# A change to a kernel

A Trainium2 kernel in Tile. Each change is traced through the code before it is run; then its result is given, and at the end why.

## The inputs

From the reference program:

~~~python
D_MODEL = 1024
BATCH = 1
SEQ = 1024
DEPTH = 2
N_MIXERS = 2
RMS_EPS = 1e-6
LN_EPS = 1e-5
GMLP_EXPAND = 2
GMLP_WIDTH = GMLP_EXPAND * D_MODEL
GMLP_CHUNK = 128
GMLP_GROUPS = 8
GMLP_GROUP_WIDTH = GMLP_WIDTH // GMLP_GROUPS
HEAD_DIM = 64
HEADS_PER_GROUP = D_MODEL // HEAD_DIM
DILATED_GROUPS = ((128, 1), (512, 4), (2048, 16))
N_DIL_GROUPS = len(DILATED_GROUPS)
ATTN_WIDTH = HEADS_PER_GROUP * HEAD_DIM
ATTN_BLOCK = 128
ROPE_THETA = 10000.0
N_A_LAYERS = (DEPTH + 1) // 2
N_B_LAYERS = DEPTH // 2
kernel_name = "hybrid_gmlp_dilated_attn_trunk"
_drawn_inputs = setup_inputs
def setup_inputs(seed: int = 0) -> dict:
    key = jax.random.key(seed)
    ks = jax.random.split(key, 12)
    D = D_MODEL
    x = jax.random.normal(ks[0], (BATCH, SEQ, D), jnp.float32)
    norm_pre = 1.0 + 0.05 * jax.random.normal(ks[1], (DEPTH, D), jnp.float32)
    norm_post = 1.0 + 0.05 * jax.random.normal(ks[2], (DEPTH, D), jnp.float32)
    a_w_in = jax.random.normal(ks[3], (N_A_LAYERS, D, 3 * GMLP_WIDTH), jnp.float32) * D ** -0.5
    a_ln_g = 1.0 + 0.05 * jax.random.normal(ks[4], (N_A_LAYERS, GMLP_WIDTH), jnp.float32)
    a_ln_b = 0.02 * jax.random.normal(ks[5], (N_A_LAYERS, GMLP_WIDTH), jnp.float32)
    a_w_s = jax.random.normal(ks[6], (N_A_LAYERS, GMLP_GROUPS, GMLP_CHUNK, GMLP_CHUNK), jnp.float32) * GMLP_CHUNK ** -0.5
    a_b_s = 1.0 + 0.1 * jax.random.normal(ks[7], (N_A_LAYERS, GMLP_GROUPS, GMLP_CHUNK), jnp.float32)
    a_w_out = jax.random.normal(ks[8], (N_A_LAYERS, GMLP_WIDTH, D), jnp.float32) * GMLP_WIDTH ** -0.5
    b_w_in = jax.random.normal(ks[9], (N_B_LAYERS, D, N_DIL_GROUPS * 3 * ATTN_WIDTH + ATTN_WIDTH), jnp.float32) * D ** -0.5
    b_w_out = jax.random.normal(ks[10], (N_B_LAYERS, ATTN_WIDTH, D), jnp.float32) * ATTN_WIDTH ** -0.5
    return {"x": x, "norm_pre": norm_pre, "norm_post": norm_post,
            "a_w_in": a_w_in, "a_ln_g": a_ln_g, "a_ln_b": a_ln_b, "a_w_s": a_w_s,
            "a_b_s": a_b_s, "a_w_out": a_w_out, "b_w_in": b_w_in, "b_w_out": b_w_out}
def setup_inputs(seed=0):
    import zlib
    import numpy as np
    out = dict(_drawn_inputs(seed))
    spreads = {}
    factors = {'a_ln_b': 5.168}
    for name, (base, spread) in spreads.items():
        noise = np.random.default_rng([zlib.crc32(name.encode()), seed]).standard_normal(out[name].shape)
        drawn = base * np.exp(spread * noise) if base else spread * noise
        out[name] = __import__('jax').numpy.asarray(drawn.astype(out[name].dtype))
    for name, factor in factors.items():
        out[name] = (out[name] * factor).astype(out[name].dtype)
    return out
~~~

## The kernel

This version passes the check below.

~~~python
from collections import deque
from contextlib import ExitStack
from itertools import chain
import concourse.bass as bass
import concourse.tile as tile
from concourse import mybir
from concourse._compat import with_exitstack
from concourse.masks import make_identity
F32 = mybir.dt.float32
F32R = mybir.dt.float32r
AF = mybir.ActivationFunctionType
ALU = mybir.AluOpType
P = 128
T = 1024
D = 1024
NT = T // P
NK = D // P
GW = 2048
NG = 8
HD = 64
RATE = 0.125
WAIT = 16
SOON = 300
SLOW = 4
RATE2 = 1.0
RATE3 = 0.16
RMS_EPS = 1e-6
LN_EPS = 1e-5
@with_exitstack
def trunk_kernel(
    ctx: ExitStack,
    tc: tile.TileContext,
    x: bass.AP,
    gpre: bass.AP,
    gpost: bass.AP,
    wv: bass.AP,
    wuz: bass.AP,
    lng: bass.AP,
    lnb: bass.AP,
    wst: bass.AP,
    bsp: bass.AP,
    woa: bass.AP,
    wb: bass.AP,
    wob: bass.AP,
    cosd: bass.AP,
    sind: bass.AP,
    maskd: bass.AP,
    mask2d: bass.AP,
    out: bass.AP,
):
    nc = tc.nc
    const = ctx.enter_context(tc.tile_pool(name="const", bufs=1))
    hpool = ctx.enter_context(tc.tile_pool(name="hpool", bufs=1))
    wp = ctx.enter_context(tc.tile_pool(name="wp", bufs=1))
    dram = ctx.enter_context(tc.tile_pool(name="dram", bufs=1, space=bass.MemoryType.DRAM))
    ps = ctx.enter_context(tc.tile_pool(name="ps", bufs=1, space=bass.MemoryType.PSUM))
    ident = const.tile([P, P], F32, name="ident")
    make_identity(nc, ident)
    nhalf = const.tile([P, 8], F32, name="nhalf")
    nc.vector.memset(nhalf, -0.5)
    x1d = dram.tile([T, D], F32, name="x1d")
    vd = [dram.tile([T, 256], F32, name=f"vd{g}") for g in range(NG)]
    yad = [dram.tile([P, T], F32, name=f"yad{c}") for c in range(16)]
    ybd = [dram.tile([P, T], F32, name=f"ybd{c}") for c in range(6)]
    od = [[[dram.tile([P, T], F32, name=f"od{q}_{pr}_{g}") for g in range(3)] for pr in range(2)] for q in range(4)]
    sd = [[dram.tile([T, 12], F32, name=f"sd{q}_{pr}") for pr in range(2)] for q in range(4)]
    wd = [[dram.tile([3, 2, T], F32, name=f"wd{q}_{pr}") for pr in range(2)] for q in range(4)]
    PSB = {"mm": 3, "s": 2, "t": 2, "o": 1}
    def psum(tag, shape, name):
        return ps.tile(shape, F32, tag=tag, bufs=PSB[tag], name=name)
    def mm3(pso, l_hi, l_lo, r_hi, r_lo, start, stop, chained=False):
        nc.tensor.matmul(out=pso, lhsT=l_hi, rhs=r_hi, start=start, stop=False, skip_group_check=chained)
        nc.tensor.matmul(out=pso, lhsT=l_hi, rhs=r_lo, start=False, stop=False, skip_group_check=chained)
        nc.tensor.matmul(out=pso, lhsT=l_lo, rhs=r_hi, start=False, stop=stop, skip_group_check=chained)
    def add(out, a, b, eng=None):
        (eng or nc.vector).tensor_tensor(out=out, in0=a, in1=b, op=ALU.add)
    def sub(out, a, b, eng=None):
        (eng or nc.vector).tensor_tensor(out=out, in0=a, in1=b, op=ALU.subtract)
    def mul(out, a, b, eng=None):
        (eng or nc.vector).tensor_tensor(out=out, in0=a, in1=b, op=ALU.mult)
    def split(hi, lo, src, lo_eng=None):
        nc.scalar.copy(out=hi, in_=src)
        sub(lo, src, hi.bitcast(F32), lo_eng)
    def rstd_of(pool, sq, name, given=None):
        ms = pool.tile([P, 1], F32, tag="ms", name=f"ms_{name}", bufs=4) if pool else given[:, 0:1]
        add(ms, sq[:, 0:1], sq[:, 1:2])
        nc.vector.tensor_scalar(out=ms, in0=ms, scalar1=1.0 / D, scalar2=RMS_EPS, op0=ALU.mult, op1=ALU.add)
        r = pool.tile([P, 1], F32, tag="rstd", name=f"rstd_{name}", bufs=4) if pool else given[:, 1:2]
        nc.gpsimd.tensor_tensor(out=r, in0=ms, in1=nhalf[:, 0:1], op=ALU.pow)
        return r
    def squares(pool, sq, dh, src, name, junk=None):
        if junk is None:
            junk = pool.tile([P, 512], F32, tag="junk", bufs=1, name=f"jk_{name}_{dh}")
        nc.scalar.activation(out=junk, in_=src, func=AF.Square, accum_out=sq[:, dh:dh + 1])
    def new_ops(name, which=range(1, 8), ops=None):
        his, los = ops or ({}, {})
        for i in which:
            his[i] = hpool.tile([P, 4, 512], F32R, tag=f"ohi{i}", name=f"{name}_hi{i}")
            los[i] = hpool.tile([P, 4, 512], F32R, tag=f"olo{i}", name=f"{name}_lo{i}")
        return his, los
    flip = [0]
    def put_op(ops, i, a, t, name):
        flip[0] ^= 1
        pt = psum("s" if flip[0] else "t", [P, 4, P], f"pt_{name}_{i}")
        for j in range(4):
            nc.tensor.transpose(out=pt[:, j, :], in_=a[:, j * P:(j + 1) * P], identity=ident)
        split(ops[0][i][:, :, t * P:(t + 1) * P], ops[1][i][:, :, t * P:(t + 1) * P], pt)
    def put_top(ops, h0, t, name):
        put_op(ops, 1, h0[:, 0:512], t, name)
        put_op(ops, 2, h0[:, 512:1024], t, name)
    def put_rest(pool, ops, h0, h1, t, name, first):
        a11, a12, a21, a22 = h0[:, 0:512], h0[:, 512:1024], h1[:, 0:512], h1[:, 512:1024]
        s1 = pool.tile([P, 512], F32, tag="sums", bufs=2, name=f"sums_{name}")
        add(s1, a21, a22)
        sub(a21, a11, a21, first)
        sub(a11, s1, a11, nc.gpsimd)
        sub(a12, a12, a11, nc.gpsimd)
        for i, a in ((4, a22), (5, s1), (7, a21), (6, a11), (3, a12)):
            put_op(ops, i, a, t, name)
    HALVES = (slice(0, 512), slice(512, 1024))
    def norm_rows(pool, h, xt, gb, name):
        sq = pool.tile([P, 2], F32, tag="sqn", name=f"sqn_{name}", bufs=4)
        for dh in range(2):
            squares(pool, sq, dh, xt[:, HALVES[dh]], name)
        r = rstd_of(pool, sq, name)
        for hs_ in HALVES:
            nc.vector.scalar_tensor_tensor(out=h[:, hs_], in0=xt[:, hs_], scalar=r, in1=gb[:, hs_], op0=ALU.mult, op1=ALU.mult)
    def wtile(pool, tag, shape, dt, name):
        return pool.tile(shape, dt, tag=tag, bufs=WBUF[id(pool)][tag], name=name)
    WBUF = {id(wp): {"wraw": 5, "wt": 3, "whi": 4, "wlo": 4}}
    class Right:
        def __init__(self, pool, src, shape, name):
            self.pool, self.src, self.shape, self.name = pool, src, shape, name
            self.b, self.raws, self.ops = {}, {}, {}
        def load(self):
            for j in (0, 2, 1, 3):
                self.b[j] = wtile(self.pool, "wraw", self.shape, F32, f"wb{j}_{self.name}")
                nc.sync.dma_start(out=self.b[j], in_=self.src(j))
        def only(self, i):
            j = {1: 0, 2: 2}[i]
            self.raws = {i: wtile(self.pool, "wraw", self.shape, F32, f"we{j}_{self.name}")}
            nc.sync.dma_start(out=self.raws[i], in_=self.src(j))
            self.get(i)
        def sums(self):
            b11, b12, b21, b22 = (self.b[j] for j in range(4))
            t1, t2, t4 = (wtile(self.pool, "wt", self.shape, F32, f"wt{j}_{self.name}") for j in (1, 2, 4))
            sub(t1, b12, b11, nc.gpsimd)
            sub(t2, b22, t1, nc.gpsimd)
            sub(b12, b22, b12, nc.gpsimd)
            sub(t4, b21, t2, nc.gpsimd)
            self.raws = {1: b11, 6: t2, 2: b21, 7: b12, 5: t1, 4: t4, 3: b22}
        def get(self, i):
            hi = wtile(self.pool, "whi", self.shape, F32R, f"whi{i}_{self.name}")
            lo = wtile(self.pool, "wlo", self.shape, F32R, f"wlo{i}_{self.name}")
            split(hi, lo, self.raws[i])
            self.ops[i] = (hi, lo)
    class Chunk:
        def __init__(self, name, tags, new, rights, product, consume, out=lambda th, ct: None, done=None, hooks=None):
            self.name, self.tags, self.new, self.rights = name, tags, new, rights
            self.product, self.consume, self.out, self.done = product, consume, out, done
            self.hooks = hooks or {}
            self.J = range(len(tags) // 3)
            self.loaded, self.ready = False, set()
        def load(self):
            if not self.loaded:
                self.loaded = True
                for w in self.rights:
                    w.load()
                for w in self.rights:
                    w.sums()
        def early(self, i):
            self.ready.add(i)
            for w in self.rights:
                w.only(i)
        def prep(self, i):
            if i not in self.ready:
                self.load()
                self.ready.add(i)
                for w in self.rights:
                    w.get(i)
        def banks(self, n):
            k = len(self.J)
            return [psum(t, [P, 512], f"p{n}{j}_{self.name}") for j, t in enumerate(self.tags[n * k:n * k + k])]
        def news(self, nm):
            return [self.new(f"{nm}_{j}_{self.name}") for j in self.J]
        def each(self, f, *lists):
            for j in self.J:
                f(*(x[j] for x in lists))
        def copied(self, nm, p):
            c = self.news(nm)
            self.each(lambda o, a: nc.scalar.copy(out=o, in_=a), c, p)
            return c
        def run(self, i):
            if i == 1:
                self.pb = self.banks(0)
            elif i == 2:
                self.pa = self.banks(1)
            elif i == 5:
                self.pc = self.banks(2)
            p = self.pa if i == 2 else self.pc if i in (5, 3) else self.pb
            yield from self.product(self, i, p, i in (1, 2, 5))
            if i == 1:
                self.s1 = self.copied("s1", p)
            elif i == 2:
                c = self.out(0, 0) or self.s1
                self.each(add, c, p, self.s1)
                self.consume(0, 0, c)
            elif i == 6:
                self.x1 = self.copied("x1", p)
            elif i == 7:
                x2 = self.copied("x2", p)
                c = self.out(1, 1) or x2
                self.each(add, c, self.pc, x2)
                self.consume(1, 1, c)
            elif i == 4:
                c = self.out(1, 0)
                if c:
                    self.each(lambda o, a: nc.scalar.copy(out=o, in_=a), c, p)
                self.consume(1, 0, c or p)
            elif i == 3:
                c = self.out(0, 1) or self.x1
                self.each(add, c, p, self.x1)
                self.consume(0, 1, c)
                if self.done:
                    self.done()
            if i in self.hooks:
                self.hooks[i]()
    def in_turn(chunks, early=False, banks=5):
        out, n = [], 0
        if early:
            a, b = chunks[:2]
            out = [(a, 1), (a, 2), (b, 1), (b, 2), (a, 6), (a, 5), (a, 7), (b, 6), (a, 4)]
            out += [(a, 3), (b, 5), (b, 7)] if banks == 3 else [(b, 5), (a, 3), (b, 7)]
            n = 2
        for c, last in zip(chunks[n:], [chunks[n - 1] if n else None, *chunks[n:]]):
            if banks == 3:
                out += [(c, 1), (last, 4), (last, 3), (c, 6), (c, 2), (c, 5), (c, 7)]
            else:
                out += [(c, 1), (last, 4), (c, 2), (last, 3), (c, 6), (c, 5), (c, 7)]
        out += [(chunks[-1], 4), (chunks[-1], 3)]
        return [(c, i) for c, i in out if c]
    def pipeline(tasks, ahead, then=()):
        full = [*tasks, *then]
        at = 0
        for n, (c, i) in enumerate(tasks):
            while at < min(len(full), n + ahead + 1):
                full[at][0].prep(full[at][1])
                at += 1
            for d, _ in full[at:at + 2]:
                d.load()
            yield from c.run(i)
    def proj_t(src, ops, new, name, consume, tags=("mm",) * 3, **more):
        w = Right(wp, lambda j: src[:, j], [P, 4, P], name)
        def product(chunk, i, pp, first):
            whi, wlo = w.ops[i]
            for k in range(4):
                mm3(pp[0], whi[:, k, :], wlo[:, k, :], ops[0][i][:, k, :], ops[1][i][:, k, :], first and k == 0, k == 3, True)
                yield
        if "out" in more:
            out = more.pop("out")
            more["out"] = lambda th, ct: [out(th, ct)]
        return Chunk(name, tags, new, [w], product, lambda th, ct, a: consume(th, ct, a[0]), **more)
    def run(gen):
        for _ in gen:
            pass
    actx = ExitStack()
    stp = actx.enter_context(tc.tile_pool(name="stp", bufs=1, reuse_waits="tile"))
    stats = stp.tile([P, NT, NG, 6], F32, name="stats")
    mv = stp.tile([P, NT, 2], F32, name="mv")
    lrs = stp.tile([P, NT], F32, name="lrs")
    lms = stp.tile([P, NT], F32, name="lms")
    aops = new_ops("a", (1, 2))
    with ExitStack() as vctx:
        vp = vctx.enter_context(tc.tile_pool(name="vp", bufs=1, reuse_waits="tile"))
        WBUF[id(vp)] = {"wraw": 4, "wt": 3, "whi": 3, "wlo": 3}
        sp = vctx.enter_context(tc.tile_pool(name="sp", bufs=1, reuse_waits="tile"))
        gb = sp.tile([P, D], F32, name="gb")
        row = {}
        a11 = sp.tile([P, 4, 512], F32, name="a11")
        def stand_in(tag, name):
            return hpool.tile([P, 4, 512], F32, tag=tag, name=name)
        a12, a21, a22 = stand_in("olo3", "a12"), stand_in("olo7", "a21"), stand_in("ohi3", "a22")
        kept = [[a11, a12], [a21, a22]]
        squared = stand_in("ohi6", "squared")
        def newv(n):
            return vp.tile([P, 512], F32, tag="vu", bufs=11, name=f"v_{n}")
        def fast(out, a, b, op):
            nc.vector.scalar_tensor_tensor(out=out, in0=a, scalar=1.0, in1=b, op0=ALU.mult, op1=op)
        def load_row(t):
            row[t] = sp.tile([P, D], F32, tag="row", bufs=4, name=f"row{t}")
            nc.sync.dma_start(out=row[t], in_=x[t * P:(t + 1) * P, :])
        def norm_row(t):
            sq = sp.tile([P, 2], F32, tag="sq", bufs=4, name=f"sqa_{t}")
            junk = squared[:, t % 2 * 2:t % 2 * 2 + 2, :].rearrange("p a b -> p (a b)")
            nc.scalar.activation(out=junk, in_=row[t], func=AF.Square, accum_out=sq[:, 0:1])
            nc.vector.tensor_scalar(out=sq[:, 0:1], in0=sq[:, 0:1], scalar1=1.0 / D, scalar2=RMS_EPS, op0=ALU.mult, op1=ALU.add)
            nc.gpsimd.tensor_tensor(out=sq[:, 1:2], in0=sq[:, 0:1], in1=nhalf[:, 0:1], op=ALU.pow)
            for hs_ in HALVES:
                nc.vector.scalar_tensor_tensor(out=row[t][:, hs_], in0=row[t][:, hs_], scalar=sq[:, 1:2], in1=gb[:, hs_], op0=ALU.mult, op1=ALU.mult)
        def turn_row(t):
            th, ts = t // 4, slice(t % 4 * P, t % 4 * P + P)
            for ch in range(2):
                pt = psum("t", [P, 4, P], f"pta_{t}_{ch}")
                for j in range(4):
                    nc.tensor.transpose(out=pt[:, j, :], in_=row[t][:, (4 * ch + j) * P:(4 * ch + j + 1) * P], identity=ident)
                if th == 0:
                    hi, lo = (aops[n][1 + ch][:, :, ts] for n in range(2))
                    nc.scalar.copy(out=hi, in_=pt)
                    fast(lo, pt, hi.bitcast(F32), ALU.subtract)
                nc.scalar.copy(out=kept[th][ch][:, :, ts], in_=pt)
        def put(i, src, eng=None):
            new_ops("a", (i,), aops)
            for j in range(4):
                hi, lo = aops[0][i][:, j, :], aops[1][i][:, j, :]
                nc.scalar.copy(out=hi, in_=src[:, j, :])
                if eng:
                    sub(lo, src[:, j, :], hi.bitcast(F32), eng)
                else:
                    fast(lo, src[:, j, :], hi.bitcast(F32), ALU.subtract)
        def v_weights(cv):
            return [Right(pool, lambda j, kh=kh: wv[cv, kh, :, j], [P, 2, 256], f"v{cv}{kh}") for kh, pool in enumerate((wp, vp))]
        def v_chunk(cv):
            wk = v_weights(cv)
            def product(chunk, i, pp, first):
                for j in range(2):
                    for jj in range(2):
                        ts = slice((2 * j + jj) * P, (2 * j + jj + 1) * P)
                        for k in range(4):
                            whi, wlo = wk[k // 2].ops[i]
                            mm3(pp[j][:, jj * 256:jj * 256 + 256], aops[0][i][:, k, ts], aops[1][i][:, k, ts], whi[:, k % 2, :], wlo[:, k % 2, :], first and jj == k == 0, k == 3, True)
                return ()
            def consume(th, nh, aps):
                g = 2 * cv + nh
                for j in range(2):
                    o = newv(f"c10_{j}_v{cv}") if (th, nh) == (1, 0) else aps[j]
                    nc.scalar.activation(out=o, in_=aps[j], func=AF.Gelu)
                    for jj in range(2):
                        t = 4 * th + 2 * j + jj
                        nc.vector.bn_stats(out=stats[:, t, g, :], in_=o[:, jj * 256:jj * 256 + 256])
                    r0 = (4 * th + 2 * j) * P
                    nc.sync.dma_start(out=vd[g][r0:r0 + 2 * P, :].rearrange("(b p) c -> p b c", p=P), in_=o.rearrange("p (b c) -> p b c", c=256))
            return Chunk(f"v{cv}", ("mm", "o" if cv % 2 else "mm", "s", "s", *(("s", "s") if cv == 1 else ("t", "t"))), newv, wk, product, consume)
        vs = [v_chunk(cv) for cv in range(4)]
        a, b, c, d = vs
        load_row(0)
        nc.sync.dma_start(out=gb, in_=gpre[0].partition_broadcast(P))
        a.early(1)
        load_row(1)
        load_row(2)
        b.early(1)
        load_row(3)
        for t in range(4):
            norm_row(t)
            turn_row(t)
        a.early(2)
        b.early(2)
        for t in range(4, NT):
            load_row(t)
        run(a.run(1))
        run(b.run(1))
        for t in range(4, NT):
            norm_row(t)
            turn_row(t)
        run(a.run(2))
        run(b.run(2))
        s1, s2, s3 = stand_in("ohi7", "s1"), stand_in("ohi4", "s2"), stand_in("olo4", "s3")
        def each(op, out, l, r):
            for j in range(4):
                fast(out[:, j, :], l[:, j, :], r[:, j, :], op)
        rest = [(a, 5), (a, 6), (a, 7), (b, 5), (b, 6), (a, 4), (a, 3), (b, 7), (c, 1), (b, 4), (b, 3)]
        rest += [(c, i) for i in (2, 6, 5, 7)]
        rest += [(d, 1), (c, 4), (d, 2), (c, 3)] + [(d, i) for i in (6, 5, 7, 4, 3)]
        a.prep(5)
        each(ALU.add, s1, a21, a22)
        put(5, s1)
        a.prep(6)
        each(ALU.subtract, s2, s1, a11)
        put(6, s2)
        each(ALU.subtract, s3, a11, a21)
        a.prep(7)
        put(7, s3)
        run(pipeline(rest[:2], 1, rest[2:]))
        each(ALU.subtract, a11, a12, s2)
        run(pipeline(rest[2:4], 1, rest[4:]))
        put(4, a22, nc.gpsimd)
        put(3, a11)
        run(pipeline(rest[4:], 1))
    for t in range(NT):
        nc.vector.bn_aggr(out=mv[:, t, :], in_=stats[:, t, :, :])
    nc.vector.tensor_scalar(out=lms, in0=mv[:, :, 1], scalar1=LN_EPS, scalar2=None, op0=ALU.add)
    nc.gpsimd.tensor_tensor(out=lrs, in0=lms, in1=nhalf, op=ALU.pow)
    yp = actx.enter_context(tc.tile_pool(name="yp", bufs=1, reuse_waits="tile"))
    with ExitStack() as uctx:
        ap = uctx.enter_context(tc.tile_pool(name="ap", bufs=1, reuse_waits="tile"))
        def newa(n):
            return ap.tile([P, 512], F32, tag="u", bufs=13, name=f"a_{n}")
        AT = ("mm", "t", "mm")
        def uz_chunks(g):
            us, got = {}, {}
            def fetch():
                v = ap.tile([P, NT, 256], F32, tag="v", bufs=2, name=f"v{g}")
                nc.sync.dma_start(out=v, in_=vd[g].rearrange("(b p) c -> p b c", p=P))
                lgb = ap.tile([P, 256], F32, tag="lgb", bufs=2, name=f"lgb{g}")
                lbb = ap.tile([P, 256], F32, tag="lbb", bufs=2, name=f"lbb{g}")
                nc.sync.dma_start(out=lgb, in_=lng[g].partition_broadcast(P))
                nc.sync.dma_start(out=lbb, in_=lnb[g].partition_broadcast(P))
                ws = ap.tile([P, P], F32, tag="ws", bufs=2, name=f"ws{g}")
                nc.sync.dma_start(out=ws, in_=wst[g])
                nc.gpsimd.affine_select(out=ws, in_=ws, pattern=[[1, P]], compare_op=ALU.is_ge, fill=0.0, base=0, channel_multiplier=-1)
                bb = ap.tile([P, P], F32, tag="bb", bufs=2, name=f"bb{g}")
                nc.sync.dma_start(out=bb, in_=bsp[g].partition_broadcast(P))
                got.update(v=v, lgb=lgb, lbb=lbb, ws=ws, bb=bb)
            def normalise():
                v = got["v"]
                for t in range(NT):
                    nc.vector.tensor_scalar(out=v[:, t, :], in0=v[:, t, :], scalar1=mv[:, t, 0:1], scalar2=lrs[:, t:t + 1], op0=ALU.subtract, op1=ALU.mult)
                mul(v, v, got["lgb"].unsqueeze(1).broadcast_to([P, NT, 256]))
                add(v, v, got["lbb"].unsqueeze(1).broadcast_to([P, NT, 256]))
            def u_out(th, ct, c):
                o = newa(f"u10_{g}") if (th, ct) == (1, 0) else c
                nc.scalar.activation(out=o, in_=c, func=AF.Gelu)
                us[th, ct] = o
            def z_out(th, ct, c):
                v, ws, bb = got["v"], got["ws"], got["bb"]
                sz = newa(f"z10_{g}") if (th, ct) == (1, 0) else c
                nc.scalar.activation(out=sz, in_=c, func=AF.Silu)
                psv = psum("s", [P, 4, P], f"psv_{g}_{ct}_{th}")
                for j in range(4):
                    nc.tensor.matmul(out=psv[:, j, :], lhsT=v[:, 4 * th + j, ct * P:ct * P + P], rhs=ws, start=True, stop=True)
                sv = newa(f"sv_{g}_{ct}_{th}")
                add(sv.rearrange("p (n t) -> p n t", t=P), psv, bb.unsqueeze(1).broadcast_to([P, 4, P]))
                mul(sz, sz, us[th, ct], nc.gpsimd)
                mul(sv, sv, sz)
                nc.sync.dma_start(out=yad[2 * g + ct][:, th * 512:th * 512 + 512], in_=sv)
            return [
                proj_t(wuz[2 * g], aops, newa, f"u{g}", u_out, AT, hooks={1: fetch, 6: normalise}),
                proj_t(wuz[2 * g + 1], aops, newa, f"z{g}", z_out, AT),
            ]
        run(pipeline(in_turn([c for g in range(NG) for c in uz_chunks(g)]), 3))
    WK = 9
    bops = new_ops("b")
    with ExitStack() as octx:
        op = octx.enter_context(tc.tile_pool(name="op", bufs=1, reuse_waits="tile"))
        gpb = op.tile([P, D], F32, name="gpb")
        nc.sync.dma_start(out=gpb, in_=gpost[0].partition_broadcast(P))
        g1b = op.tile([P, D], F32, name="g1b")
        nc.sync.dma_start(out=g1b, in_=gpre[1].partition_broadcast(P))
        yts, sq2, hs = {}, {}, {}
        turn = [0]
        def wout_unit(tiles, dh):
            nm = f"{dh}_{tiles[0]}_{len(tiles)}"
            ds_ = slice(dh * 512, dh * 512 + 512)
            h0, h1 = tiles[0] // 4, tiles[-1] // 4 + 1
            nt = len(tiles) // (h1 - h0)
            po = {}
            for t in tiles:
                turn[0] = (turn[0] + 1) % 4
                po[t] = psum("mm" if turn[0] else "o", [P, 512], f"po_{dh}_{t}")
                if t not in yts:
                    yts[t] = op.tile([P, D], F32, tag="wk", bufs=WK, name=f"yt_{t}")
                    sq2[t] = op.tile([P, 2], F32, tag="sq2", bufs=8, name=f"sq2_{t}")
            for c in range(16):
                wr = wtile(wp, "wraw", [P, 512], F32, f"wr_{nm}_{c}")
                nc.sync.dma_start(out=wr, in_=woa[c, dh])
                oh = wtile(wp, "whi", [P, 512], F32R, f"oh_{nm}_{c}")
                ol = wtile(wp, "wlo", [P, 512], F32R, f"ol_{nm}_{c}")
                split(oh, ol, wr)
                yr = yp.tile([P, h1 - h0, nt, P], F32, tag="yr", bufs=4, name=f"yr_{nm}_{c}")
                t0 = tiles[0] % 4 * P
                nc.sync.dma_start(out=yr.rearrange("p h n t -> p h (n t)"), in_=yad[c].rearrange("p (h t) -> p h t", h=2)[:, h0:h1, t0:t0 + nt * P])
                yh = yp.tile([P, len(tiles), P], F32R, tag="yh", bufs=3, name=f"yh_{nm}_{c}")
                yl = yp.tile([P, len(tiles), P], F32R, tag="yl", bufs=3, name=f"yl_{nm}_{c}")
                split(yh, yl, yr.rearrange("p h n t -> p (h n) t"))
                for n, t in enumerate(tiles):
                    mm3(po[t], yh[:, n, :], yl[:, n, :], oh, ol, c == 0, c == 15)
            for t in tiles:
                squares(op, sq2[t], dh, po[t], f"o{t}")
                mul(yts[t][:, ds_], po[t], gpb[:, ds_])
        def post(t):
            r = rstd_of(op, sq2[t], f"pa_{t}")
            xt = op.tile([P, D], F32, tag="wk", bufs=WK, name=f"xr_{t}")
            nc.sync.dma_start(out=xt, in_=x[t * P:(t + 1) * P, :])
            for hs_ in HALVES:
                nc.vector.scalar_tensor_tensor(out=xt[:, hs_], in0=yts[t][:, hs_], scalar=r, in1=xt[:, hs_], op0=ALU.mult, op1=ALU.add)
            nc.sync.dma_start(out=x1d[t * P:(t + 1) * P, :], in_=xt)
            norm_rows(op, yts[t], xt, g1b, f"b{t}")
            hs[t] = yts[t]
            if t < 4:
                put_top(bops, hs[t], t, f"b{t}")
            else:
                put_rest(op, bops, hs[t - 4], hs[t], t - 4, f"b{t - 4}", nc.vector)
        wout_unit((0, 1, 4, 5), 0)
        wout_unit((0, 1, 4, 5), 1)
        for t in (0, 4, 1, 5):
            post(t)
        wout_unit((2, 3, 6, 7), 0)
        wout_unit((2, 3), 1)
        post(2)
        post(3)
        wout_unit((6, 7), 1)
        post(6)
        post(7)
    actx.close()
    bctx = ExitStack()
    bp = bctx.enter_context(tc.tile_pool(name="bp", bufs=1, reuse_waits="tile"))
    def toks(a, g, b0, nb):
        if g == 0:
            return a[:, b0 * P:(b0 + nb) * P]
        if g == 1:
            n = b0 % 2
            return a.rearrange("p (l r) -> p r l", r=4)[:, b0 // 2, n * P:(n + nb) * P]
        return a.rearrange("p (l r) -> p r l", r=8)[:, b0, :]
    RUNS = (1, 4, 8)
    def by_token(a, g):
        return a if g == 0 else a.rearrange("p (l r) -> p r l", r=RUNS[g])
    def by_block(a, g):
        return a if g == 0 else a.rearrange("p (r l) -> p r l", r=RUNS[g])
    def block(a, g, b, prev=0):
        if g == 0:
            return a[:, (b - prev) * P:(b + 1) * P].rearrange("p (n l) -> p n l", l=P)
        if g == 1:
            return a.rearrange("p (n r l) -> p r n l", n=2, r=4)[:, b // 2, b % 2 - prev:b % 2 + 1, :]
        return a.rearrange("p (b n l) -> p b n l", b=8, n=1)[:, b]
    def half_of(a, g, th):
        if g == 2:
            return a.rearrange("p (b n l) -> p n b l", b=8, n=2)[:, th]
        return by_block(a[:, th * 512:th * 512 + 512], g)
    cos_t = bp.tile([P, T], F32, name="cos_t")
    sin_t = bp.tile([P, T], F32, name="sin_t")
    mask = bp.tile([P, 256], F32, name="mask")
    mask2 = bp.tile([P, P], F32, name="mask2")
    nc.sync.dma_start(out=cos_t, in_=cosd)
    nc.sync.dma_start(out=sin_t, in_=sind)
    nc.sync.dma_start(out=mask, in_=maskd)
    nc.sync.dma_start(out=mask2, in_=mask2d)
    def newb(n):
        return bp.tile([P, 512], F32, tag="u", bufs=9, name=f"b_{n}")
    def qk_tile(n):
        return bp.tile([P, T], F32, tag="qk", bufs=5, name=n)
    def v_tile(n):
        return bp.tile([P, D], F32, tag="V", bufs=2, name=n)
    VS, QK, SZ, TURN = {}, {}, {}, {}
    YL = {}
    def v_chunk(q, g):
        vts = {}
        def out(th, ct):
            if ct not in vts:
                vts[ct] = qk_tile(f"vt_{q}_{g}_{ct}")
            return vts[ct][:, th * 512:th * 512 + 512]
        def turned(pr):
            V = v_tile(f"V_{q}_{g}_{pr}").rearrange("p (b h d) -> p b h d", b=8, h=2)
            for b4 in range(2):
                pt = psum("t", [P, 4, P], f"pvt_{q}_{g}_{pr}_{b4}")
                for j in range(4):
                    nc.tensor.transpose(out=pt[:, j, :], in_=toks(vts[pr], g, 4 * b4 + j, 1), identity=ident)
                nc.scalar.copy(out=V[:, 4 * b4:4 * b4 + 4].rearrange("p j h d -> p j (h d)"), in_=pt)
            VS[q, g, pr] = V
            yield
        def done():
            TURN[q, g] = turned(1)
            later(turned(0), 4)
        return proj_t(wb[q * 10 + g * 3], bops, newb, f"bv{q}{g}", lambda th, ct, o: None, out=out, done=done)
    def qk_chunk(q, g, pr):
        nm = f"{q}_{g}_{pr}"
        got = {}
        def qk_out(th, xy, a):
            ts = slice(th * 512, th * 512 + 512)
            c = newb(f"c{xy}{th}_{nm}")
            mul(by_block(c, g), by_token(a, g), by_token(cos_t[:, ts], g))
            s_ = newb(f"s10_{nm}") if (th, xy) == (1, 0) else a
            mul(s_, a, sin_t[:, ts])
            got[th, xy] = (c, s_)
            if (th, 1 - xy) not in got:
                return
            if not QK.get((q, g, pr)):
                QK[q, g, pr] = (qk_tile(f"Q_{nm}"), qk_tile(f"K_{nm}"))
            Qt, Kt = QK[q, g, pr]
            xc, xs = got[th, 0]
            yc, ys = got[th, 1]
            sub(by_block(xc, g), by_block(xc, g), by_token(ys, g))
            add(by_block(yc, g), by_block(yc, g), by_token(xs, g))
            for i, (dst, o) in enumerate(((Qt, 0), (Qt, 64), (Kt, 0), (Kt, 64))):
                nc.sync.dma_start(out=half_of(dst[o:o + 32, :], g, th), in_=by_block(xc[32 * i:32 * i + 32, :], g))
                nc.sync.dma_start(out=half_of(dst[o + 32:o + 64, :], g, th), in_=by_block(yc[32 * i:32 * i + 32, :], g))
        def done():
            later(lambda: attention(q, g, pr), WAIT)
            if (q, g, pr) == (3, 2, 1):
                rate[0] = RATE3
        return proj_t(wb[q * 10 + g * 3 + 1 + pr], bops, newb, f"bqk{nm}", qk_out, done=done)
    def z_chunk(q):
        def z_out(th, ct, c):
            o = newb(f"z10_{q}") if (th, ct) == (1, 0) else c
            nc.scalar.activation(out=o, in_=c, func=AF.Silu)
            if q == 3:
                SZ[q, th, ct] = o
                return
            while (q, ct, th) not in merged:
                step_slow()
            y, kept = newb(f"y_{q}_{ct}_{th}"), ybd[2 * q + ct][:, HALVES[th]]
            nc.sync.dma_start(out=y, in_=kept)
            mul(o, o, y, nc.gpsimd)
            nc.sync.dma_start(out=kept, in_=o)
        return proj_t(wb[q * 10 + 9], bops, newb, f"bz{q}", z_out, hooks={2: lambda: prep(0), 7: lambda: prep(1)} if q == 3 else None)
    merged, through = set(), set()
    slow = deque()
    class Unit:
        def __init__(self, att, u):
            self.q, self.g, self.pr, self.st = att
            self.n = 4 if self.g == 2 else 2
            self.b, self.last = self.n * u, self.n * u + self.n == 8
            self.nm = f"{self.q}_{self.g}_{self.pr}_{u}"
            self.lone = self.g == 2
            if self.lone:
                self.use = [[j] for j in range(4)]
            else:
                self.use = [[2 * j + kk for kk in range(0 if self.prev(self.b + j) else 1, 2)] for j in range(2)]
            self.first = self.use[0][0]
        def prev(self, b):
            return (self.g == 0 and b > 0) or (self.g == 1 and b % 2 == 1)
        def scores(self):
            Qt, Kt = QK[self.q, self.g, self.pr]
            pss = [psum("s", [P, 512], f"s_{self.nm}_{hh}") for hh in range(2)]
            for j, use in enumerate(self.use):
                b, cs = self.b + j, slice(use[0] * P, use[-1] * P + P)
                for hh in range(2):
                    hs_ = slice(64 * hh, 64 * hh + 64)
                    q_ = block(Qt[hs_, :], self.g, b)
                    k_ = block(Kt[hs_, :], self.g, b, len(use) - 1)
                    nc.tensor.matmul(out=pss[hh][:, cs].rearrange("p (n l) -> p n l", l=k_.shape[2]), lhsT=q_, rhs=k_, start=True, stop=True)
            self.S = [bp.tile([P, 512], F32, tag="St", bufs=2, name=f"St_{self.nm}_{hh}") for hh in range(2)]
            with tc.high_priority(SOON):
                for j, use in enumerate(self.use):
                    cs = slice(use[0] * P, use[-1] * P + P)
                    mk = mask2 if self.lone else mask[:, use[0] % 2 * P:256]
                    for hh in range(2):
                        m, z = (self.st[:, self.b + j, hh, i:i + 1] for i in range(2))
                        nc.vector.tensor_tensor_reduce(
                            out=self.S[hh][:, cs], in0=pss[hh][:, cs], in1=mk, scale=-0.125, scalar=3.0e38,
                            op0=ALU.add, op1=ALU.min, accum_out=m)
                        nc.scalar.activation(out=self.S[hh][:, cs], in_=self.S[hh][:, cs], func=AF.Exp, scale=-1.0, bias=m, accum_out=z)
            if self.last:
                self.stats_out()
        def stats_out(self):
            sv, ws, to = self.st.rearrange("p b h s -> p b (h s)"), slice(4 * self.g, 4 * self.g + 4), sd[self.q][self.pr]
            if self.g == 0:
                nc.sync.dma_start(out=to.rearrange("(b i) w -> i b w", i=P)[:, :, ws], in_=sv)
            elif self.g == 1:
                for n in range(2):
                    nc.sync.dma_start(
                        out=to.rearrange("(n i r) w -> n i r w", i=P, r=4)[n, :, :, ws],
                        in_=sv.rearrange("p (r n) w -> n p r w", n=2)[n])
            else:
                nc.sync.dma_start(out=to.rearrange("(i b) w -> i b w", b=8)[:, :, ws], in_=sv)
        def transp(self):
            self.PT = bp.tile([P, 2, 4, P], F32, tag="PT", bufs=2, name=f"PT_{self.nm}")
            pT = [psum("t", [P, 4, P], f"pT_{self.nm}_{hh}") for hh in range(2)]
            for hh in range(2):
                for use in self.use:
                    for k in use:
                        nc.tensor.transpose(out=pT[hh][:, k, :], in_=self.S[hh][:, k * P:k * P + P], identity=ident)
                with tc.high_priority(SOON):
                    nc.scalar.copy(out=self.PT[:, hh, self.first:], in_=pT[hh][:, self.first:])
        def values(self):
            V, w = VS[self.q, self.g, self.pr], self.n * P
            po = psum("o", [P, w], f"po_{self.nm}")
            if self.lone:
                todo = [(self.b + j, j, 1, j * P) for j in range(4)]
            else:
                todo = [(self.b, 1, 2, 0), (self.b + 1, 3, 1, P)]
                if self.first == 0:
                    todo.insert(0, (self.b - 1, 0, 1, 0))
            for n, (kb, k, m, o) in enumerate(todo):
                for hh in range(2):
                    nc.tensor.matmul(
                        out=po[64 * hh:64 * hh + 64, o:o + m * P], lhsT=V[:, kb, hh, :], rhs=self.PT[:, hh, k:k + m, :].rearrange("p k i -> p (k i)"),
                        start=n == 0, stop=n == len(todo) - 1, skip_group_check=True)
            oT = bp.tile([P, 512], F32, tag="oT", bufs=1, name=f"oT_{self.nm}")[:, 0:w]
            with tc.high_priority(SOON):
                nc.scalar.copy(out=oT, in_=po)
            nc.sync.dma_start(out=od[self.q][self.pr][self.g][:, self.b * P:self.b * P + w], in_=oT)
            if self.last:
                through.add((self.q, self.g, self.pr))
            if self.last and self.g == 2 and self.q < 3:
                slow.append(merge(self.q, self.pr))
    def attention(q, g, pr):
        st = bp.tile([P, 8, 2, 2], F32, tag="st", bufs=2, name=f"st_{q}_{g}_{pr}")
        units = [Unit((q, g, pr, st), u) for u in range(2 if g == 2 else 4)]
        return units[:2] + [TURN.pop((q, g))] + units[2:] if pr == 0 else units
    going = [None, None]
    def attend(unit):
        if going[0]:
            going[0].transp()
        if going[1]:
            going[1].values()
        if unit:
            unit.scores()
        going[:] = [unit, going[0]]
    def merge(q, pr, last=False):
        c, nm = 2 * q + pr, f"{q}_{pr}"
        if last:
            os_ = [qk_tile(f"mo_{nm}_{g}") for g in range(3 - pr)] + [v_tile(f"mo_{nm}_2")] * pr
            for g in range(3):
                nc.sync.dma_start(out=os_[g], in_=od[q][pr][g])
            yield
        mg = bp.tile([P, 8, 12], F32, tag="mg", bufs=1, name=f"mg_{nm}")
        nc.sync.dma_start(out=mg, in_=sd[q][pr].rearrange("(b i) w -> i b w", i=P))
        yield
        yield
        mv_ = mg.rearrange("p b (g h s) -> p b g h s", g=3, h=2)
        nmx, sm = mv_[:, :, :, :, 0], mv_[:, :, :, :, 1]
        e = bp.tile([P, 3, 2, 8], F32, tag="e", bufs=1, name=f"e_{nm}")
        eg = [e[:, g].rearrange("p h b -> p b h") for g in range(3)]
        nc.vector.tensor_tensor(out=eg[1], in0=nmx[:, :, 0], in1=nmx[:, :, 1], op=ALU.min)
        nc.vector.tensor_tensor(out=eg[0], in0=eg[1], in1=nmx[:, :, 2], op=ALU.min)
        for g in (2, 1, 0):
            sub(eg[g], eg[0], nmx[:, :, g])
        nc.scalar.activation(out=e, in_=e, func=AF.Exp)
        for g in range(3):
            mul(sm[:, :, g], sm[:, :, g], eg[g])
        total = sm[:, :, 0]
        add(total, total, sm[:, :, 1])
        add(total, total, sm[:, :, 2])
        nc.vector.reciprocal(out=total, in_=total)
        for g in range(3):
            mul(eg[g], eg[g], total)
        yield
        if not last:
            yield
            yield
            yield
        wt_ = psum("t", [P, P], f"wT_{nm}")
        nc.tensor.transpose(out=wt_[0:48, :], in_=e.rearrange("p g h b -> p (g h b)"), identity=ident)
        wT = bp.tile([P, 512], F32, tag="oT", bufs=1, name=f"wTs_{nm}")[0:48, 0:P]
        nc.scalar.copy(out=wT, in_=wt_[0:48, :])
        nc.sync.dma_start(out=wd[q][pr].rearrange("g h (b i) -> (g h b) i", i=P), in_=wT)
        yield
        def load(th, g):
            o = bp.tile([P, 512], F32, tag="mo", bufs=2, name=f"mo_{nm}_{th}_{g}")
            w = bp.tile([P, 512], F32, tag="mw", bufs=2, name=f"mw_{nm}_{th}_{g}")
            src = od[q][pr][g]
            if g == 0:
                nc.sync.dma_start(out=o, in_=src[:, HALVES[th]])
            elif g == 1:
                nc.sync.dma_start(out=o.rearrange("p (r i) -> p r i", r=4), in_=src.rearrange("p (r n i) -> n p r i", r=4, n=2)[th])
            else:
                nc.sync.dma_start(out=o.rearrange("p (b i) -> p b i", b=8), in_=src.rearrange("p (b n i) -> n p b i", b=8, n=2)[th])
            for h in range(2):
                nc.sync.dma_start(out=w[64 * h:64 * h + 64, :], in_=wd[q][pr][g, h, HALVES[th]].partition_broadcast(64))
            return o, w
        def weighted(g, ow):
            o, w = ow
            wv_ = w.rearrange("p (i r) -> p i r", r=RUNS[g])
            mul(wv_, o.rearrange("p (r i) -> p i r", r=RUNS[g]), wv_)
            return w
        if last:
            def whole(tag):
                return bp.tile([P, D], F32, tag=tag, bufs=2, name=f"mw_{tag}_{nm}")
            wide = [whole("V"), None, cos_t] if pr == 0 else [sin_t, whole("PT"), whole("PT")]
            ws_ = [[w[:, hs_] for hs_ in HALVES] if w is not None else
                   [bp.tile([P, 512], F32, tag="mo", bufs=2, name=f"mwh_{nm}_{th}") for th in range(2)] for w in wide]
            def spread(g, h, cols, tile_, hs_):
                nc.sync.dma_start(out=tile_[64 * h:64 * h + 64, cols], in_=wd[q][pr][g, h, hs_].partition_broadcast(64))
            for g in range(3):
                for h in range(2):
                    if (pr, g) == (0, 1):
                        for th in range(2):
                            spread(g, h, slice(0, 512), ws_[g][th], HALVES[th])
                    else:
                        spread(g, h, slice(0, D), wide[g], slice(0, D))
            yield
            for th in range(2):
                ows = []
                for g in range(3):
                    wv_ = ws_[g][th].rearrange("p (i r) -> p i r", r=RUNS[g])
                    ov = os_[g].rearrange("p (r n i) -> p n r i", n=2, r=RUNS[g])[:, th] if g else os_[0][:, HALVES[th]].unsqueeze(1)
                    mul(wv_, ov.rearrange("p r i -> p i r"), wv_)
                    ows.append(ws_[g][th])
                add(ows[0], ows[0], ows[1])
                add(ows[0], ows[0], ows[2])
                sz = SZ[q, th, pr]
                mul(sz, ows[0], sz)
                split(YL[c][:, 0, HALVES[th]], YL[c][:, 1, HALVES[th]], sz)
                yield
            return
        for th in range(2):
            ow0, ow1 = load(th, 0), load(th, 1)
            yield
            acc = ow0[0]
            mul(acc, acc, ow0[1])
            ow2 = load(th, 2)
            add(acc, acc, weighted(1, ow1))
            yield
            add(acc, acc, weighted(2, ow2))
            nc.sync.dma_start(out=ybd[c][:, HALVES[th]], in_=acc)
            merged.add((q, pr, th))
            yield
    side = deque()
    credit, rate = [0.5], [RATE]
    now = [0]
    def later(work, wait=0):
        side.append((now[0] + wait, work))
    def step_side(force=False):
        while side:
            at, work = side[0]
            if at > now[0] and not force:
                return False
            if isinstance(work, Unit):
                side.popleft()
                attend(work)
                return True
            if callable(work):
                side.popleft()
                side.extendleft((at, w) for w in reversed(work()))
                continue
            try:
                next(work)
                return True
            except StopIteration:
                side.popleft()
        if force and any(going):
            attend(None)
            return True
        return False
    def step_slow():
        while slow:
            try:
                next(slow[0])
                return
            except StopIteration:
                slow.popleft()
    def drive(gen):
        for _ in gen:
            now[0] += 1
            if now[0] % SLOW == 0:
                step_slow()
            credit[0] = min(credit[0] + rate[0], 2.0)
            if credit[0] >= 1.0:
                credit[0] -= 1.0
                step_side()
    htags = [f"o{w}{i}" for i in (6, 2, 5, 7, 4, 3) for w in ("hi", "lo")]
    WO = []
    def wo_tile(c, his, los):
        WO.append((his, los))
        for dh in range(2):
            wr = wtile(wp, "wraw", [P, 512], F32, f"bwr_{c}_{dh}")
            nc.sync.dma_start(out=wr, in_=wob[c, dh])
            split(his[dh], los[dh], wr)
    def prep(c):
        YL[c] = hpool.tile([P, 2, T], F32R, tag=htags[2 * c], name=f"yl{c}")
        w = hpool.tile([P, 2, D], F32R, tag=htags[2 * c + 1], name=f"wo{c}")
        wo_tile(c, *([w[:, i, hs_] for hs_ in HALVES] for i in range(2)))
        for th in range(2):
            yr = wtile(wp, "wt", [P, 512], F32, f"byr_{c}_{th}")
            nc.sync.dma_start(out=yr, in_=ybd[c][:, HALVES[th]])
            split(YL[c][:, 0, HALVES[th]], YL[c][:, 1, HALVES[th]], yr, nc.gpsimd)
    chunks = []
    for q in range(4):
        for g in range(3):
            chunks += [v_chunk(q, g), qk_chunk(q, g, 0), qk_chunk(q, g, 1)]
            if 0 < q < 3 and g == 1:
                chunks.append(z_chunk(q - 1))
    chunks += [z_chunk(2), z_chunk(3)]
    tasks = in_turn(chunks, True, 3)
    run(pipeline(tasks[:4], 3, tasks[4:]))
    with tc.manual_schedule(engines={mybir.EngineType.PE}):
        drive(pipeline(tasks[4:], 3))
    for c in (6, 7):
        YL[c] = hpool.tile([P, 2, T], F32R, tag=("ohi1", "olo1")[c - 6], name=f"yl{c}")
    while slow:
        step_slow()
    part = [(t, dh) for t in range(NT) for dh in range(2)]
    PO = {}
    def out_mm(t, dh, cs, tag):
        if (t, dh) not in PO:
            PO[t, dh] = psum(tag, [P, 512], f"bpo_{t}_{dh}")
        tsl = slice(t * P, (t + 1) * P)
        for c in cs:
            mm3(PO[t, dh], YL[c][:, 0, tsl], YL[c][:, 1, tsl], WO[c][0][dh], WO[c][1][dh], c == 0, c == 7)
    def fill():
        for c in range(6):
            if c < 4:
                prep(c + 2)
            for n in range(3):
                out_mm(*part[n], [c], "mm")
                yield
        while step_side(True):
            pass
        for c in (6, 7):
            wo_tile(c, *([wtile(wp, t_, [P, 512], F32R, f"{t_}o{c}{dh}") for dh in range(2)] for t_ in ("whi", "wlo")))
        for n, tag in ((3, "s"), (4, "s"), (5, "o"), (6, "t"), (7, "t")):
            for c in range(6):
                out_mm(*part[n], [c], tag)
                yield
    def ending():
        m = merge(3, 0, True)
        while step_side(True):
            if (3, 2, 0) in through:
                next(m, None)
            yield
        yield from m
        yield from merge(3, 1, True)
    rest = ending()
    for n, _ in enumerate(fill()):
        if (n + 1) * RATE2 // 1 > n * RATE2 // 1:
            next(rest, None)
    run(rest)
    gqb = [bp.tile([P, 2, 256], F32, tag="St", bufs=2, name=f"gqb{dh}").rearrange("p a b -> p (a b)") for dh in range(2)]
    for dh in range(2):
        nc.sync.dma_start(out=gqb[dh], in_=gpost[1, HALVES[dh]].partition_broadcast(P))
    small = bp.tile([P, NT, 4], F32, tag="mg", bufs=1, name="small")
    for t in range(NT):
        tsl = slice(t * P, (t + 1) * P)
        xt = qk_tile(f"bxr_{t}")
        nc.sync.dma_start(out=xt, in_=x1d[tsl, :])
        yt = [newb(f"byt_{t}_{dh}") for dh in range(2)]
        sq = small[:, t, 0:2]
        for dh in range(2):
            out_mm(t, dh, range(6 if (t, dh) in PO else 0, 8), "mm")
            squares(bp, sq, dh, PO[t, dh], f"bo{t}", bp.tile([P, 512], F32, tag="mo", bufs=2, name=f"jk_{t}_{dh}"))
            mul(yt[dh], PO[t, dh], gqb[dh])
        r = rstd_of(None, sq, f"pb_{t}", small[:, t, 2:4])
        for dh, hs_ in enumerate(HALVES):
            nc.vector.scalar_tensor_tensor(out=xt[:, hs_], in0=yt[dh], scalar=r, in1=xt[:, hs_], op0=ALU.mult, op1=ALU.add)
            nc.sync.dma_start(out=out[tsl, hs_], in_=xt[:, hs_])
    bctx.close()
def _consts(np):
    inv = (1.0 / (np.float32(10000.0) ** (np.arange(0, HD, 2, dtype=np.float32) / np.float32(HD)))).astype(np.float32)
    ang = (np.arange(T, dtype=np.float32)[:, None] * inv[None, :]).astype(np.float32)
    cos = np.ascontiguousarray(np.tile(np.cos(ang).astype(np.float32).T, (4, 1)))
    sin = np.ascontiguousarray(np.tile(np.sin(ang).astype(np.float32).T, (4, 1)))
    neg = np.float32(-1.0e30)
    i = np.arange(P)[:, None]
    j = np.arange(2 * P)[None, :]
    rel = P + i - j
    mask = np.where((rel >= 0) & (rel <= P), np.float32(0.0), neg).astype(np.float32)
    j2 = np.arange(P)[None, :]
    mask2 = np.where((i % 2 == j2 % 2) & (j2 <= i), np.float32(0.0), neg).astype(np.float32)
    return cos, sin, mask, mask2
def kernel(x, norm_pre, norm_post, a_w_in, a_ln_g, a_ln_b, a_w_s, a_b_s, a_w_out, b_w_in, b_w_out):
    import numpy as np
    import concourse.bacc as _bacc
    from concourse.bass_utils import run_bass_kernel_spmd as _run
    c = np.ascontiguousarray
    xs = c(np.asarray(x)[0])
    def blocks(w, n):
        return w.reshape(2, 4, P, 2, n).transpose(2, 0, 3, 1, 4).reshape(P, 4, 4, n)
    aw = np.asarray(a_w_in)[0]
    wv = np.stack([blocks(aw[:, GW + 512 * i:GW + 512 * i + 512], 256) for i in range(4)])
    wv = wv.reshape(4, P, 4, 2, 2, 256).transpose(0, 3, 1, 2, 4, 5)
    wuz = np.stack([blocks(aw[:, o + 256 * g:o + 256 * g + 256], P) for g in range(NG) for o in (0, 2 * GW)])
    wst = c(np.asarray(a_w_s)[0].transpose(0, 2, 1))
    woa = np.asarray(a_w_out)[0].reshape(16, P, 2, 512).transpose(0, 2, 1, 3)
    bw = np.asarray(b_w_in)[0]
    cols = []
    for q in range(4):
        for g in range(3):
            b0 = g * 3072
            cols.append(b0 + 2048 + q * 256 + np.arange(256))
            for pr in range(2):
                hA = (4 * q + 2 * pr) * HD
                hB = hA + HD
                r32 = np.arange(32)
                base = [b0 + hA, b0 + hB, b0 + 1024 + hA, b0 + 1024 + hB]
                cols.append(np.concatenate([o + r32 for o in base] + [o + 32 + r32 for o in base]))
        cols.append(9216 + q * 256 + np.arange(256))
    wb = np.stack([blocks(bw[:, cc], P) for cc in cols])
    wob = np.asarray(b_w_out)[0].reshape(8, P, 2, 512).transpose(0, 2, 1, 3)
    cos, sin, mask, mask2 = _consts(np)
    ins = [
        ("x", xs),
        ("gpre", c(np.asarray(norm_pre))),
        ("gpost", c(np.asarray(norm_post))),
        ("wv", c(wv)),
        ("wuz", c(wuz)),
        ("lng", c(np.asarray(a_ln_g)[0].reshape(NG, 256))),
        ("lnb", c(np.asarray(a_ln_b)[0].reshape(NG, 256))),
        ("wst", wst),
        ("bsp", c(np.asarray(a_b_s)[0])),
        ("woa", c(woa)),
        ("wb", c(wb)),
        ("wob", c(wob)),
        ("cosd", cos),
        ("sind", sin),
        ("maskd", mask),
        ("mask2d", mask2),
    ]
    nc = _bacc.Bacc("TRN2", target_bir_lowering=False, num_devices=1, dynamic_dma_scratch_size=1024)
    arrays, args = {}, []
    for name, a in ins:
        arrays[f"in_{name}_dram"] = a
        args.append(nc.dram_tensor(f"in_{name}_dram", a.shape, mybir.dt.from_np(a.dtype), kind="ExternalInput").ap())
    args.append(nc.dram_tensor("out_0_dram", (T, D), F32, kind="ExternalOutput").ap())
    with tile.TileContext(nc) as tc:
        trunk_kernel(tc, *args)
    r = _run(nc, [arrays], core_ids=[0])
    return r.results[0]["out_0_dram"].reshape(1, T, D)
~~~

## The check

Each version is built for the chip and then run in the instruction-level simulator with its race detector on. The run must end, and the outputs must be finite and agree with the reference within bounds. A version can fail by a data race, a semaphore race, a deadlock, NaN or inf, wrong values, a read of memory that it has not written, or a refusal by the build. The simulator fills memory that was never written with NaN and refuses most reads of bytes that still belong to an earlier tile. Tile gives a tile its slot at its first write; tiles of one tag take their slots in the order in which the code first writes them, while other ready work may be reordered; a deadlock over slots is found when the kernel is built.

## Change 1, to the kernel above

~~~diff
--- before.py
+++ after.py
@@ -18,7 +18,7 @@
 GW = 2048
 NG = 8
 HD = 64
-RATE = 0.125
+RATE = 0.127
 WAIT = 16
 SOON = 300
 SLOW = 4
~~~

### Trace

1. Hunk 1: `RATE` goes from 0.125 to 0.127. It seeds `rate` in `credit, rate = [0.5], [RATE]`, read only in `drive`. It sets the ticks at which `step_side()` emits side work (`turned`, `attend`) among the layer-B projection matmuls. Tags touched: PSUM "s" (2), "t" (2), "o" (1), "mm" (3); SBUF "qk" (5), "V" (2), "st", "St", "PT" (2 each), "oT" (1), "u" (9). No shape, index, operand or instruction is added.

2. Ticks. `product` yields 4 times per task, 7 tasks per chunk, 28 ticks per chunk. There are 36 + 2 + 2 = 40 chunks, 280 tasks; `tasks[4:]` gives 1104 ticks. In `in_turn(..., True, 3)` the first 12 tasks leave chunk 1 open. Chunk n ≥ 2 occupies tasks 12+7(n−2) onward, and `(last, 3)` is its third task. So `done` of chunk m ≥ 1 runs after task index 14+7(m−1), at now = 4·(11+7(m−1)) = 28m+16. Chunk 0 finishes at index 9, now = 24.

3. Step ticks. `credit` is reduced by 1 whether or not `step_side` does work. Old: step k falls at tick 8k−4, i.e. 4, 12, 20, and so on, 3.5 per chunk. New: ceil((k−0.5)/0.127) = 4, 12, 20, 28, 36, 44, 52, 60, 67, 75, 83, 91, 99, 107, 115, 123, 130, or 3.556 per chunk. Each step comes at the same tick or earlier, by one tick per 64.

4. Demand per (q, g<2): `turned(0)` 1 step, units 4 + 4, `turned(1)` 1 step. An exhausted generator is popped inside the same call, so the total is 10 steps. For g = 2 it is 1+2+1+2 = 6. Per q that is 26 steps against 35 or more supplied, so the queue does not grow.

5. First trips. `turned(0)` is due at 28, attention(0,0,0) at 44+16 = 60, attention(0,0,1) at 72+16 = 88, the next `turned(0)` at 100+4 = 104.
Old: 28 turn; 60, 68 units; 76 turn(1); 84, 92 units; 100–124 pr 1 units; 132 next turn.
New: 28; 60, 67; 75; 83, 91; 99–123; 130.
The order of side items is identical here and only shifted earlier.

6. Can a unit read unwritten Q/K? `later(lambda: attention(q, g, pr), WAIT)` is queued in `done`, after all four `consume` calls, and `if at > now[0] and not force: return False` holds it back. The FIFO puts `turned(0)` before pr 0 units and `TURN.pop` before pr 1 units, so `VS[q, g, pr]` exists when `values` runs. This does not depend on the rate.

7. Can merge read early? `slow.append(merge(...))` sits in `values` of the last g = 2 unit, after its `od` DMA; `stats_out` came two attends earlier. `values` of a last unit waits for two more `attend` calls, supplied by the next attention. z_chunk(q−1) follows the q, g = 1 chunks, when units of (q, 0) have long passed, and `while (q, ct, th) not in merged: step_slow()` then finds the generator. An earlier schedule only queues it sooner, so the loop ends.

8. Slot deadlock under `manual_schedule` on PE? "qk" allocation order per group is vt0, vt1, Q0, K0, Q1, K1 in 5 slots. K1 needs vt0 freed by `turned(0)`, long emitted. The next vt0 needs vt1 freed by `turned(1)` (tick 75, allocated about 88). The next vt1 needs Q0 freed by the last pr 0 `scores` (91; written at chunk 3's task 7, tick 88, by a vector add). That add frees "mm" banks which PE needs at the following chunk's `(c, 6)`/`(c, 2)`, ticks 100 onward, after 91. Readers that free slots come earlier with a higher rate, which loosens every such wait.

9. The opposite direction: side work emitted earlier needs "V", "s", "t", "o", "PT", "St" slots. Apart from "t", which the slow merge's `wt_` takes too, these are freed by earlier side items in the same FIFO, whose relative order is fixed. V(0,1,0) at 130 takes the slot of V(0,0,0), whose last `values` ran at 107. "oT" is shared with `wTs` in the slow merge; its interleaving shifts, but each tile is freed by its own outgoing DMA.

10. Where the queue idles, a phase shift can place a due item on a step up to 7 ticks later than under the old rate. The old phase itself alternates by 4 per chunk (28 mod 8), so the margins in step 8 vary; not every group was run by hand.

11. End. `rate[0] = RATE3` is set at chunk 37's `done`, tick 1052, whatever `RATE` is. Attention(3,2,1) is due at 1068, with about 8 steps left before 1104. merge(2,1) was queued during q = 3, g = 0, so `prep` and `fill` read finished `ybd`. `ending` gates on `through` and forced draining.

12. Weighing. No data read moves ahead of its writer, and Tile supplies the semaphores. The riskiest spot is "qk" slot reuse under the fixed PE order, a possible build-time deadlock from step 10's phase shift. It is eased by `credit[0] + rate[0]` delivering the freeing `scores` sooner. The version should pass.

Verdict before the run: it passes the check (chance of passing: 85 in 100).

### Result

The version deadlocked.

~~~text
DeadlockException: Deadlock detected!
Tile vt_3_1_1_15830 (needed by I-15831, InstTensorTensor from kernel.py::76) is waiting for a slot of tag 'qk' of pool 'bp' (bufs=5); all of that tag's slots are held by K_3_0_0_15369, K_3_0_1_15632, Q_3_0_0_15368, Q_3_0_1_15631, vt_3_1_0_15764.
Tile whi7_bqk3_1_0_15982 (needed by I-15984, InstTensorCopy from kernel.py::82) is waiting for a slot of tag 'whi' of pool 'wp' (bufs=4); all of that tag's slots are held by whi2_bqk3_1_0_15888, whi3_bv31_15812, whi5_bqk3_1_0_15905, whi6_bqk3_1_0_15832.
Tile wb3_bqk3_1_1_15915 (needed by I-15916, InstDMACopy from kernel.py::138) is waiting for a slot of tag 'wraw' of pool 'wp' (bufs=5); all of that tag's slots are held by wb0_bqk3_1_1_15909, wb1_bqk3_1_0_15651, wb1_bqk3_1_1_15913, wb2_bqk3_1_1_15911, wb3_bqk3_1_0_15653.
Tile mo_2_1_0_2_16068 (needed by I-16070, InstDMACopy from kernel.py::746) is waiting for a slot of tag 'mo' of pool 'bp' (bufs=2); all of that tag's slots are held by mo_2_1_0_0_15998, mo_2_1_0_1_16003.
If the tiles on a line above must be live at the same time, raise bufs= for their tag or give some of them another tag.
  line 993, in kernel: with tile.TileContext(nc) as tc:
~~~

## Trying a fix

The message's first line leaves `vt_3_1_1` without a "qk" slot: both Q/K pairs of (3,0) and `vt_3_1_0` hold all 5. Its add, at task 7 of chunk 32 (tick 900), must read `pc` before that chunk's task 3 accumulates there, from tick 909. PE order is fixed, so the fourth `scores` of (3,0,0), which ends `Q_3_0_0`, must be emitted by 908. Attention is due at 856+16 = 872. At 0.125 its five steps (two units, `turned(1)`, two units) fall at 876 to 908. `RATE = 0.127` puts an idle step at 871, then 878, 886, 894, 902, 910: too late. Five steps at any phase need 40 ticks; the window 872 to 908 has 37. `WAIT = 13` supplies 40 and keeps the new rate. The other three lines are likely stalls behind PE.

~~~diff
--- before.py
+++ after.py
@@ -20,5 +20,5 @@
 HD = 64
 RATE = 0.127
-WAIT = 16
+WAIT = 13
 SOON = 300
 SLOW = 4
~~~

Attention(3,0,0) becomes due at 869, takes the step at 871 and emits its fourth `scores` at 902, before 909. The other groups keep five steps inside their windows. Queue order is unchanged, and attention still enters after all Q/K writes, so no read precedes its writer and no space is added. The remaining risk is another slot cycle hidden behind this one, in the slow merges or in "u", since their interleaving with side work shifts. Chance of passing: 86 in 100.

The patched version passed the check.

The run confirms that `WAIT = 13` with `RATE = 0.127` builds and passes; the patched version was not run on a chip. The patch cures the fault for the check by timing, with no added slot. It gives up three ticks between the Q/K writes and the `scores` that read them in PE order. Charging `credit[0] -= 1.0` in `drive` only when `step_side()` does work would be another place to mend.

## Why change 1 failed

The deciding rule comes from the code: with PE order fixed by `manual_schedule`, the last reader on PE that frees a slot has to be emitted before the first PE instruction that waits for the slot's next writer. `credit[0] -= 1.0` is spent even when nothing is due, so the phase matters. At 0.125 the phase alone protected group (3,0), with zero margin: the fifth step fell on the last admissible tick, 908.

On a chip. The build stops while the instructions are being ordered, so no program exists and nothing reaches a chip.

The trace in hindsight. Step 8 found the right slot and writer but closed it with "Readers that free slots come earlier with a higher rate, which loosens every such wait." That fails when the queue is idle. Step 8 also set the deadline at "ticks 100 onward". `p = ... self.pc if i in (5, 3)` shows that task 3 reuses the bank, so the limit is 96 for chunk 3, or 28n+12 for chunk n. The vt0 write of chunk 3 comes at tick 80, not "about 88".

Step 10 named the phase shift and stopped at "not every group was run by hand". Running the idle-queue groups against 28n+12 at the old `WAIT` gives 178 ≤ 180, 343 ≤ 348, 626 ≤ 628, then 910 > 908 for (3,0). In the patched version the last of these becomes 902.

Step 12 repeated the false easing. Step 7's "An earlier schedule only queues it sooner" rests on the same false premise, since the new rate does not serve every item earlier. Step 4's "35 or more supplied" is false for q = 0, whose 9 chunks supply about 32 steps, still more than the 26 needed. In step 11, about 6 steps remain after 1068, not 8.

To carry over. When a pacing constant changes in a kernel with a fixed PE order, compute for every group the tick of the last reader on PE that frees a slot and compare it with the first PE instruction that depends on the slot's next writer. Where the counter also spends credit on steps that find nothing due, a higher rate can serve a due item later.
